# A change to a kernel

A Trainium2 kernel in raw Bass. Each change is traced through the code before it is run; then its result is given, and at the end why.

## The inputs

From the reference program:

~~~python
D_MODEL = 2048
BATCH = 1
SEQ = 256
DEPTH = 1
CHUNK = 64
EPS = 1e-6
NEG_INF = -1e30
D_MIX = D_MODEL
SSD_HEADS = 16
SSD_HEAD_DIM = (D_MIX // 2) // SSD_HEADS
D_SSD = SSD_HEADS * SSD_HEAD_DIM
SSD_GROUPS = 2
D_STATE = 128
CONV_WIDTH = 4
CONV_DIM = D_SSD + 2 * SSD_GROUPS * D_STATE
ATT_HEADS = 16
ATT_KV_HEADS = 2
ATT_HEAD_DIM = (D_MIX - D_SSD) // ATT_HEADS
D_ATT = ATT_HEADS * ATT_HEAD_DIM
D_KV = ATT_KV_HEADS * ATT_HEAD_DIM
WINDOW = 128
WINDOW_CHUNKS = WINDOW // CHUNK
IN_SPLITS = (D_SSD, D_SSD + CONV_DIM, D_SSD + CONV_DIM + SSD_HEADS,
             D_SSD + CONV_DIM + SSD_HEADS + D_ATT,
             D_SSD + CONV_DIM + SSD_HEADS + D_ATT + D_KV)
IN_PROJ_DIM = D_SSD + CONV_DIM + SSD_HEADS + D_ATT + 2 * D_KV
PEER_HEADS = 8
PEER_N_KEYS = 128
PEER_N_EXPERTS = PEER_N_KEYS * PEER_N_KEYS
PEER_QUERY_DIM = 256
PEER_HALF = PEER_QUERY_DIM // 2
PEER_TOPK = 16
PEER_TOKEN_BLOCK = 128
kernel_name = "hybrid_ssd_swa_sink_peer_block"
def setup_inputs(seed: int = 0) -> dict:
    key = jax.random.key(seed)
    ks = jax.random.split(key, 18)
    f32 = jnp.float32
    nl = DEPTH
    def nrm(k, shape, scale):
        return jax.random.normal(k, shape, f32) * scale
    def gain(k, shape):
        return 1.0 + 0.02 * jax.random.normal(k, shape, f32)
    dt0 = jnp.exp(jax.random.uniform(ks[5], (nl, SSD_HEADS), f32, math.log(1e-3), math.log(1e-1)))
    return {
        "x": nrm(ks[0], (BATCH, SEQ, D_MODEL), 1.0),
        "norm1_g": gain(ks[1], (nl, D_MODEL)),
        "w_in": nrm(ks[2], (nl, D_MODEL, IN_PROJ_DIM), D_MODEL ** -0.5),
        "conv_w": nrm(ks[3], (nl, CONV_WIDTH, CONV_DIM), CONV_WIDTH ** -0.5),
        "conv_b": nrm(ks[4], (nl, CONV_DIM), 0.02),
        "dt_bias": dt0 + jnp.log(-jnp.expm1(-dt0)),
        "a_log": jnp.log(jax.random.uniform(ks[6], (nl, SSD_HEADS), f32, 1.0, 16.0)),
        "d_skip": gain(ks[7], (nl, SSD_HEADS)),
        "ssd_norm_g": gain(ks[8], (nl, D_SSD)),
        "attn_sinks": nrm(ks[9], (nl, ATT_HEADS), 0.5),
        "attn_norm_g": gain(ks[10], (nl, D_ATT)),
        "w_out": nrm(ks[11], (nl, D_MIX, D_MODEL), D_MIX ** -0.5),
        "norm2_g": gain(ks[12], (nl, D_MODEL)),
        "peer_wq": nrm(ks[13], (nl, D_MODEL, PEER_HEADS * PEER_QUERY_DIM), D_MODEL ** -0.5),
        "peer_keys": nrm(ks[14], (nl, PEER_HEADS, 2, PEER_N_KEYS, PEER_HALF), PEER_HALF ** -0.5),
        "peer_u": nrm(ks[15], (nl, PEER_N_EXPERTS, D_MODEL), D_MODEL ** -0.5),
        "peer_v": nrm(ks[16], (nl, PEER_N_EXPERTS, D_MODEL), PEER_HEADS ** -0.5),
        "norm_f_g": gain(ks[17], (D_MODEL,)),
    }
def setup_inputs(seed=0):
    import zlib
    import numpy as np
    out = dict(_drawn_inputs(seed))
    spreads = {}
    factors = {'conv_b': 2.71,
     'd_skip': 18.557,
     'ssd_norm_g': 12.06,
     'attn_sinks': 8.0,
     'attn_norm_g': 11.344,
     'norm2_g': 10.62,
     'norm_f_g': 7.97}
    for name, (base, spread) in spreads.items():
        noise = np.random.default_rng([zlib.crc32(name.encode()), seed]).standard_normal(out[name].shape)
        drawn = base * np.exp(spread * noise) if base else spread * noise
        out[name] = __import__('jax').numpy.asarray(drawn.astype(out[name].dtype))
    for name, factor in factors.items():
        out[name] = (out[name] * factor).astype(out[name].dtype)
    return out
~~~

## The kernel

This version passes the check below. Parts that the changes do not touch are left out, as marked.

~~~python
from contextlib import ExitStack
import concourse.bass as bass
from concourse import mybir
F32 = mybir.dt.float32
F32R = mybir.dt.float32r
U32 = mybir.dt.uint32
ALU = mybir.AluOpType
ACT = mybir.ActivationFunctionType
AX = mybir.AxisListType.X
ds = bass.ds
P = 128
T = 256
D = 2048
KT = D // P
TB = T // P
SSD_HEADS, HEAD_DIM, GROUPS = 16, 64, 2
D_SSD = SSD_HEADS * HEAD_DIM
SSD_TILES = D_SSD // P
CONV_W = 4
CONV_TILES = SSD_TILES + 2 * GROUPS
PEER_HEADS, TOPK, N_KEYS = 8, 16, 128
EPS = 1e-6
LOWEST = -3.0e38
BLK = T + P
SPARSE = 64
DENSE = T - SPARSE
SLOTS_HALF = 8
N_IN = 1 + CONV_TILES + 2 + 2 * SSD_TILES
C_DT, C_CONV, C_K, C_V, C_Z = 0, 1, 1 + CONV_TILES, 2 + CONV_TILES, 3 + CONV_TILES
C_Q = C_Z + SSD_TILES
BC_TILES = 2 * GROUPS
C_OUT = N_IN
C_WQ = C_OUT + KT
C_U = C_WQ + 2 * PEER_HEADS
C_V_TAB = C_U + N_KEYS
C_END = C_V_TAB + N_KEYS
ROUTE_STEPS = TB * PEER_HEADS
ROUTE_SPAN = 3
ROUTE_CHUNKS = ROUTE_SPAN * ROUTE_STEPS
ROUTE_BATCHES = 4
BATCH_STEPS = ROUTE_STEPS // ROUTE_BATCHES
# ... lines 42 to 47 stand in the diff
H_PARTS = 4
RING = 4
UNITS = SLOTS_HALF * PEER_HEADS
ROWS = 3
EXPORT = 4
FIRST_UNIT, LAST_UNIT = 8, 122
V_RING = 6
GATE_CHUNKS = 8
GATE_GROUPS = N_KEYS // GATE_CHUNKS
GATE_BUFS = 4
GATE_LOADS = N_KEYS - 1 - 2 * (GATE_GROUPS - 1)
X_T, H_T, Y_T, SQ, XN = (k * KT * T for k in range(5))
_small = {}
_at = 0
for _name, _n in (("ones", P), ("tri", BLK), ("window", BLK), ("g1", KT), ("g_mix", KT), ("g2", KT),
                  ("d_skip", SSD_TILES), ("conv_w", CONV_TILES * CONV_W), ("conv_b", CONV_TILES),
                  ("dt_bias", 1), ("a_log", 1), ("sinks", 2 * SSD_TILES)):
    _small[_name] = (_at, _n)
    _at += _n
SMALL = _at
class Order:
    def __init__(self, eng, sem):
        self.eng, self.sem, self.n, self.here = eng, sem, 0, 0
    def step(self, ins):
        ins.then_inc(self.sem, 1)
        self.n = self.n + 1
        self.here += 1
    def settle(self):
        self.eng.wait_ge(self.sem, self.n)
    def enter(self, i, per):
        self.base, self.per, self.here = self.n, per, 0
        self.n = self.base + i * per
    def leave(self, rounds):
        assert self.here == self.per, (self.here, self.per)
        self.n = self.base + rounds * self.per
def build(nc, x_t, small, id_iota, w_in, w_out, w_q, keys, u_tab, v_tab, g_f, out):
    h_scratch = nc.dram_tensor("h_scratch", (P, KT * DENSE), F32).ap()
    cs_scratch = nc.dram_tensor("cs_scratch", (1, SSD_HEADS * BLK), F32).ap()
    gate_scratch = nc.dram_tensor("gate_scratch", (N_KEYS, P, DENSE), F32).ap()
# ... lines 87 to 90 left out
    with ExitStack() as ctx:
# ... lines 92 to 126 left out
        ps = ctx.enter_context(nc.psum_tensor("ps", [P, 8, 512], F32))
# ... lines 128 to 183 left out
        r_sum = view(ROUTE + 1712, ROUTE_STEPS)
# ... lines 185 to 188 left out
        assert ROUTE >= (ROUTE_CHUNKS + 8) * DENSE and PICKS + 768 <= SCORES
# ... lines 190 to 204 left out
        def sm(name, lo=0, n=None):
            at, size = _small[name]
            return side[:, at + lo:at + lo + (size if n is None else n)]
# ... lines 208 to 222 left out
        lo_part, whole_sum = ([side[:, (2 + 2 * n + k) * T:(3 + 2 * n + k) * T] for k in range(2)] for n in range(2))
# ... lines 224 to 314 left out
        cleared = sem("cleared")
        scattered = [sem(f"scattered{r}") for r in range(ROUTE_STEPS)]
# ... lines 317 to 337 left out
        lo_copied = sem("lo_copied")
        added = sem("added")
# ... lines 340 to 366 left out
        def _(sp):
            def load(c, par, src):
                for half in range(2):
                    s = 2 * par + half
                    if not (isinstance(c, int) and c < 2):
                        sp.wait_ge(lo_done, 2 * c + half - 3)
                    sp.dma_start(slot(raw, s), src[:, half * PIECE:(half + 1) * PIECE]).then_inc(raw_in[s], 16)
            def load_all(tab, first, count, extra=None):
                with sp.Fori(0, count // 2) as i:
                    for j in range(2):
                        load(first + 2 * i + j, (first + j) % 2, tab[2 * i + j])
                        if extra:
                            extra(2 * i + j, (first + j) % 2)
                if count % 2:
                    load(first + count - 1, (first + count - 1) % 2, tab[count - 1])
# ... lines 382 to 385 left out
            def load_half(c, half, src):
                s = 2 * c + half
                sp.dma_start(slot(raw, s), src[:, half * PIECE:(half + 1) * PIECE]).then_inc(raw_in[s], 16)
# ... lines 389 to 407 left out
            def clear(group):
                dst = gate_scratch[ds(ZERO_CHUNKS * group, ZERO_CHUNKS)].rearrange("r c t -> c r t")
                src = zeros.rearrange("p (o t) -> p o t", o=1).broadcast_to([P, ZERO_CHUNKS, DENSE])
                sp.dma_start(dst, src).then_inc(cleared, 16)
# ... lines 412 to 417 left out
            def save_act(g):
                dst = act_scratch[EXPORT * g:EXPORT * (g + 1)].rearrange("r c t -> c r t")
                sp.wait_ge(taken, C_U + EXPORT * (g + 1))
                sp.dma_start(dst, act_out[g % 2].rearrange("p (r t) -> p r t", t=SPARSE)).then_inc(act_saved, 16)
            def load_gates(g):
                if g == 0:
                    for r in range(ROUTE_STEPS):
# ... lines 425 to 427 left out
                src = gate_scratch[GATE_CHUNKS * g:GATE_CHUNKS * (g + 1)].rearrange("r c t -> c r t")
                dst = gate_in[g % GATE_BUFS].rearrange("p (r t) -> p r t", t=DENSE)
                sp.dma_start(dst, src).then_inc(gate_back[g % GATE_BUFS], 16)
            for e in range(N_KEYS):
                load(C_U + e, (C_U + e) % 2, u_tab[e])
# ... lines 433 to 436 left out
            def load_rows(q):
                if q < RING:
                    sp.wait_ge(lo_done, 2 * C_V_TAB + q - RING + 1)
                elif q == RING:
                    sp.wait_ge(used, 2 * C_V_TAB)
                elif q >= V_RING:
# ... lines 443 to 450 left out
            for e in range(3, N_KEYS):
# ... lines 452 to 457 left out
                elif e - 3 < H_PARTS + 2:
                    a = (e - 3 - H_PARTS) * D // 2
                    sp.dma_start(g_last[:, a:a + D // 2], g_f[:, a:a + D // 2]).then_inc(gf_in, 16)
            def store(done, src, lo, hi, q):
                sp.wait_ge(done, 1)
                sp.dma_start(out[lo:hi, q * HALF_D:(q + 1) * HALF_D], src[0:hi - lo]).then_inc(stored, 16)
# ... lines 464 to 470 left out
        def _(pool):
# ... lines 472 to 476 left out
            pool.wait_ge(cleared, 16 * (N_KEYS // ZERO_CHUNKS))
# ... lines 478 to 530 left out
        def _(act):
            def cut_v_high(e):
                for half in range(2):
# ... lines 534 to 536 left out
                    nc.scalar.activation(slot(high, s), v_raw[q % V_RING], ACT.Copy).then_inc(hi_done, 1)
            def cut_high_piece(c, par, half):
                s = 2 * par + half
                act.wait_ge(raw_in[s], 16 * ((c - par) // 2 + 1) if isinstance(c, int) else 8 * (c - par) + 16)
                if not (isinstance(c, int) and c < 2):
                    act.wait_ge(used, 2 * c + half - 3)
                nc.scalar.activation(slot(high, s), slot(raw, s), ACT.Copy).then_inc(hi_done, 1)
            def cut_high(c, par):
                for half in range(2):
                    cut_high_piece(c, par, half)
# ... lines 547 to 553 left out
            nc.scalar.activation(spare, zeros[:, 0:1], ACT.Copy)
            act.wait_ge(gain_in, 16)
            for q in range(4):
                act.wait_ge(x_in[q], 16)
                for kk in range(4 * q, 4 * q + 4):
                    a, b = kk * T, (kk + 1) * T
                    nc.scalar.activation(hi_tile(kk), x_sb[:, a:b], ACT.Copy,
                                         scale=sm("g1", kk, 1)).then_inc(x_hi, 1)
                    if q < 2 and kk % 4 == 1:
                        act.wait_ge(raw_in[q], 16)
                        nc.scalar.activation(dt_part(high, q), dt_part(raw, q), ACT.Copy).then_inc(hi_done, 1)
            act.wait_ge(raw_in[2], 16)
            nc.scalar.activation(first_part(high, 0), first_part(raw, 0), ACT.Copy).then_inc(first_hi, 1)
            nc.scalar.activation(first_part(high, 1), first_part(raw, 1), ACT.Copy).then_inc(hi_done, 1)
            cut_high_piece(1, 1, 1)
# ... lines 569 to 588 left out
            for c in range(4, C_Z):
                cut_high_piece(c + 1, (c + 1) % 2, 0)
                for k in convs(c):
                    first_tap(k)
                cut_high_piece(c + 1, (c + 1) % 2, 1)
# ... lines 594 to 608 left out
            def take_pt(s):
                act.wait_ge(pt_ok, s + 1)
                nc.scalar.activation(prob_t[s % 2], ps[:, 4, :], ACT.Copy).then_inc(pt_out, 1)
            def exps(s):
# ... lines 613 to 615 left out
                for e in range(2):
                    for b, r0, r1, lo, hi in ((0, 0, HALF, 0, HALF), (0, HALF, P, 0, P), (1, 0, P, P, T)):
                        n = 2 * b + e
                        nc.scalar.activation(prob[j][r0:r1, e, lo:hi], ps[r0:r1, 2 + e, lo:hi], ACT.Exp,
# ... lines 620 to 626 left out
            def high_o(s):
                act.wait_ge(o_ok, s + 1)
                n = SSD_TILES + s
                nc.scalar.activation(act2_hi[:, n * T:(n + 1) * T], ps[:, 6, 0:T], ACT.Copy,
                                     scale=sm("g_mix", n, 1)).then_inc(o_hi_ok, 1)
            def cut_one(c, half):
                cut_high_piece(c, c % 2, half)
# ... lines 634 to 644 left out
            def high_y(g):
                act.wait_ge(y_norm, g + 1)
                part = slice(g * half_y, (g + 1) * half_y)
                nc.scalar.activation(act2_hi[:, part], y_sb[:, part], ACT.Copy).then_inc(y_hi, 1)
# ... lines 649 to 673 left out
            take_pt(last)
            high_o(last)
            act.wait_ge(o_lo_ok, SSD_TILES)
            square_o(last)
            cut_one(C_OUT + 2, 1)
            for c in (C_OUT + 3, C_OUT + 4):
                cut_high(c, c % 2)
            def out_tile(m):
                act.wait_ge(taken, C_OUT + m + 1)
                a, b = m * T, (m + 1) * T
                nc.scalar.activation(b_hi[:, a:b], h_sb[:, a:b], ACT.Copy, scale=sm("g2", m, 1)).then_inc(tile_hi, 1)
                if m > 1:
                    act.wait_ge(tile_lo, m - 1)
                nc.scalar.activation(h_sq[m % 2], h_sb[:, a:b], ACT.Square).then_inc(h_squared, 1)
            out_tile(0)
            out_tile(1)
            for m in range(3, KT):
                cut_high(C_OUT + m + 2, (C_OUT + m) % 2)
                out_tile(m - 1)
            out_tile(KT - 1)
            root(1, rs_v[:, 0:T], rs_r[:, 0:T])
            def query_step(m, j):
                if not (isinstance(m, int) and m > KT - 3):
                    cut_high(C_WQ + m + 2, (C_WQ + j) % 2)
                act.wait_ge(tile_ok, m + 1)
                nc.scalar.activation(hi_tile(m), sq_sb[:, ds(m * T, T)], ACT.Copy).then_inc(tile_hi, 1)
            with act.Fori(0, 2) as i:
                for j in range(2):
                    query_step(2 * i + j, j)
            act.wait_ge(h_turned, 1)
            nc.scalar.activation(acc_s[0:SPARSE].rearrange("p (b n) -> p b n", b=4), ps[0:SPARSE, 4:8, :],
                                 ACT.Copy).then_inc(h_tok_ok, 1)
            with act.Fori(2, KT // 2 - 1) as i:
                for j in range(2):
                    query_step(2 * i + j, j)
            cut_high(C_U, C_U % 2)
            for m in range(KT - 2, KT):
                query_step(m, m % 2)
# ... lines 712 to 727 stand in the diff
                at = e % EXPORT * SPARSE
                nc.scalar.activation(act_out[e // EXPORT % 2][:, at:at + SPARSE], src[:, DENSE:T],
                                     ACT.Gelu).then_inc(taken, 1)
            def expert_steps(lo, hi):
                for e in range(lo, hi):
                    expert_step(e)
            def soften(b):
                act.wait_ge(soft_in, b + 1)
                part = pick[2][:, b * BATCH:(b + 1) * BATCH]
                nc.scalar.activation(part, part, ACT.Exp).then_inc(soft_exp, 1)
            expert_steps(0, 2)
            act.wait_ge(h_saved, 16)
            done = 2
            for b in range(ROUTE_BATCHES):
                expert_steps(done, BATCH_CHUNKS * (b + 1) + 2)
                done = BATCH_CHUNKS * (b + 1) + 2
                soften(b)
            def round_w(e, par):
                if e:
                    act.wait_ge(used, 2 * (C_V_TAB + max(e - 2, -1)) + 2)
                nc.scalar.activation(w_t[par][:, W_HI], view(e * DENSE, DENSE), ACT.Copy)
                nc.scalar.activation(w_t[par][:, W_HI2], view(e * DENSE, SPARSE), ACT.Copy).then_inc(wh_ok, 1)
            expert_steps(done, N_KEYS - 1)
            act.wait_ge(gated, GATE_GROUPS - 1)
            round_w(0, C_V_TAB % 2)
            expert_step(N_KEYS - 1)
            for e in range(1, N_KEYS):
                cut_v_high(e)
                if e == 5:
                    act.wait_ge(gated, GATE_GROUPS)
                round_w(e, (C_V_TAB + e) % 2)
                if e == N_KEYS - 3:
                    act.wait_ge(s_summed, 1)
                    nc.scalar.activation(row_in[2][0:SPARSE], acc_s[0:SPARSE], ACT.Square,
                                         accum_out=s_col[0:SPARSE, 0:1]).then_inc(s_squared, 1)
                if e == N_KEYS - 1:
                    act.wait_ge(s_var, 1)
                    nc.scalar.activation(s_col[0:SPARSE, 2:3], s_col[0:SPARSE, 1:2], ACT.Sqrt).then_inc(s_root, 1)
            banks = lambda lo, rows: ps[rows, lo:lo + 2, :]
# ... lines 767 to 769 left out
            for q in range(2):
                nc.scalar.activation(by_bank(low_sb[low_rows, q * HALF_D:(q + 1) * HALF_D]), banks(4 + 2 * q, low_rows),
                                     ACT.Copy).then_inc(low_out, 1)
# ... lines 773 to 786 left out
            nc.scalar.activation(b_out[0][half_rows], b_sq[0][half_rows], ACT.Copy,
# ... lines 788 to 790 left out
            nc.scalar.activation(a_out[0], a_sq[0], ACT.Copy, scale=a_col[:, 4:5]).then_inc(a_left_ok, 1)
        @block.vector
        def _(dve):
# ... lines 794 to 864 left out
            def take_chunk(c):
# ... lines 866 to 870 left out
                elif c < C_K:
# ... lines 872 to 877 left out
            def dt_step(k):
# ... lines 879 to 882 left out
                elif k == 1:
                    V.scalar_tensor_tensor(out=n, in0=x, scalar=-1.0, in1=x, op0=ALU.mult,
                                           op1=ALU.min).then_inc(dt_neg, 1)
                elif k == 2:
                    own.step(V.tensor_scalar(x, x, 0.0, None, ALU.max))
                elif k == 3:
                    dve.wait_ge(dt_exp, 2)
                    own.step(V.tensor_scalar(r, e, 2.0, None, ALU.add))
                elif k == 4:
                    own.step(V.reciprocal(r, r))
                elif k == 5:
                    own.step(V.tensor_tensor(s1, e, r, ALU.mult))
                elif k == 6:
                    own.step(V.tensor_tensor(s2, s1, s1, ALU.mult))
                elif k == 7:
                    own.step(V.tensor_scalar(p, s2, 1.0 / 17, None, ALU.mult))
                elif k < 15:
                    own.step(V.scalar_tensor_tensor(out=p, in0=p, scalar=1.0 / (2 * (15 - k) + 1), in1=s2,
                                                    op0=ALU.add, op1=ALU.mult))
                elif k == 15:
                    own.step(V.scalar_tensor_tensor(out=p, in0=p, scalar=1.0, in1=s1, op0=ALU.add, op1=ALU.mult))
                elif k == 16:
# ... lines 905 to 921 left out
            DT_AT = {5: 0, 6: 3, 7: 9, 8: 15}
# ... lines 923 to 927 left out
            for c in range(4, C_Z):
                first = DT_AT[c] if c in DT_AT else 17
                cut_low_piece(c + 1, (c + 1) % 2, 0)
                if first < 17:
                    dt_step(first)
                cut_low_piece(c + 1, (c + 1) % 2, 1)
                if first < 17:
                    dt_step(first + 1)
                take_chunk(c - 1)
                if c in (5, 6, 7):
                    dt_step(first + 2)
                for k in convs(c):
                    own.step(tap(k, 1))
                    if c in (6, 7):
                        dt_step(first + 3)
                    own.settle()
                    own.step(tap(k, 2))
                    if c in (6, 7):
                        dt_step(first + 4)
                    own.settle()
                    tap(k, 3).then_inc(conv_ok, 1)
                    if c in (6, 7):
                        dt_step(first + 5)
# ... lines 951 to 967 left out
            def seg(h, p):
                if h > 1:
                    dve.wait_ge(m_ok, h - 1)
                for b, (lo, hi) in enumerate(((0, T), (T, BLK))):
                    ins = V.tensor_scalar(expo[p][:, lo:hi], cs_all[:, h * BLK + lo:h * BLK + hi],
# ... lines 973 to 1053 left out
            def gate_y(lo, hi):
                dve.wait_ge(z_ok, 1 if lo == 0 else 2)
                dve.wait_ge(y_out, SSD_HEADS)
                y = y_sb[:, lo * T:hi * T]
                V.tensor_tensor(y, y, view(QZ + (SSD_TILES + lo) * T, (hi - lo) * T), ALU.mult).then_inc(mix_ok, 1)
# ... lines 1059 to 1065 left out
            def roots_begin(src, n, width):
                v, i = rq_v[:, 0:n], rq_i[:, 0:n]
                own.step(V.tensor_scalar(v, src, 1.0 / width, EPS, ALU.mult, ALU.add))
# ... lines 1069 to 1085 left out
            def norm_y(lo, hi):
                dve.wait_ge(rows_ok, 1)
                for kk in range(lo, hi):
# ... lines 1089 to 1201 left out
                V.tensor_copy(dst[:, :, ds(m * N_KEYS, N_KEYS)],
                              ps[:, 2 + j, 0:TB * N_KEYS].rearrange("p (b n) -> p b n", b=TB)).then_inc(score_out, 1)
            def query_step(m, j):
                start = isinstance(m, int)
                if not (start and m < 2):
                    dve.wait_ge(score_ok, m - 1)
                take(C_WQ + m, (C_WQ + j) % 2, q_t[j], rs_r[:, 0:T])
                if not (start and m > KT - 2):
                    cut_low(C_WQ + m + 2, (C_WQ + j) % 2)
                if not (start and m == 0):
                    score_take(m - 1, 1 - j)
                V.scalar_tensor_tensor(out=sq_sb[:, ds(m * T, T)], in0=h_sb[:, ds(m * T, T)],
                                       scalar=side[:, ds(_small["g2"][0] + m, 1)], in1=rs_r[:, 0:T],
                                       op0=ALU.mult, op1=ALU.mult).then_inc(tile_ok, 1)
                if not (start and m == 0):
                    tile_low(m - 1)
            for m in range(2):
                query_step(m, m)
            own.step(V.memset(acc_s[SPARSE:], 0.0))
            with dve.Fori(1, KT // 2 - 1) as i:
                for j in range(2):
                    query_step(2 * i + j, j)
            for m in range(KT - 2, KT):
                query_step(m, m % 2)
            score_take(KT - 1, 1)
            tile_low(KT - 1)
            dve.wait_ge(score_out, 2 * PEER_HEADS)
            dve.wait_ge(consts_in, 16)
            iota16 = iota[:, 0:TOPK].rearrange("p (o a) -> p o a", o=1).broadcast_to([P, TOPK, TOPK])
            def best(src, spare, vals, idx, k):
                if k == 0:
                    own.step(V.max(vals[:, 0:8], src))
                elif k == 1:
                    own.step(V.max_index(idx[:, 0:8], vals[:, 0:8], src))
                    own.step(V.match_replace(spare, vals[:, 0:8], src, LOWEST))
                elif k == 2:
                    own.step(V.max(vals[:, 8:16], spare))
                else:
# ... lines 1240 to 1247 stand in the diff
                    k = ROUTE_SPAN * rr + 1 + n // 2
                    cut_low_piece(C_U + 2 * ROUTE_SPAN * i + k, (C_U + k) % 2, n % 2)
                own.step(V.tensor_copy(r_s.rearrange("p s n -> p (s n)"), big[:, ds(scores, 2 * N_KEYS)]))
                own.settle()
                for k in range(4):
                    met()
# ... lines 1254 to 1259 stand in the diff
                own.step(V.tensor_copy(r_ixf, r_ix))
                va = r_v[:, 0:TOPK].rearrange("p (a o) -> p a o", o=1).broadcast_to([P, TOPK, TOPK])
                vb = r_v[:, TOPK:2 * TOPK].rearrange("p (o b) -> p o b", o=1).broadcast_to([P, TOPK, TOPK])
                own.step(V.tensor_tensor(r_c.rearrange("p (a b) -> p a b", a=TOPK), va, vb, ALU.add))
                own.settle()
                for k in range(4):
                    met()
                    best(r_c, r_c2, r_tv, r_tp, k)
                    if k == 1:
                        cut(2)
                    own.settle()
                cut(3)
                own.step(V.tensor_scalar(r_ab[0], r_tp, 4, None, ALU.logical_shift_right))
                own.step(V.tensor_scalar(r_ab[1], r_tp, TOPK - 1, None, ALU.bitwise_and))
                own.step(V.tensor_copy(big[:, ds(PICKS + 512 + r * TOPK, TOPK)], r_tv))
                own.settle()
                for s in range(2):
                    own.step(V.tensor_tensor(r_eq[s], iota16, r_ab[s].rearrange("p (k o) -> p k o", o=1).broadcast_to(
                        [P, TOPK, TOPK]), ALU.is_equal))
                own.settle()
                for s in range(2):
                    own.step(V.tensor_tensor(r_eq[s], r_eq[s], r_ixf[:, s * TOPK:(s + 1) * TOPK].rearrange(
                        "p (o a) -> p o a", o=1).broadcast_to([P, TOPK, TOPK]), ALU.mult))
                cut(4)
                own.settle()
                for s in range(2):
# ... lines 1286 to 1296 stand in the diff
            r_top, r_total = r_sum[:, 0:BATCH_STEPS], r_sum[:, BATCH_STEPS:2 * BATCH_STEPS]
            def center(b):
                cols = slice(b * BATCH, (b + 1) * BATCH)
                part = by_head(pick[2][:, cols])
                own.step(V.tensor_copy(r_top, part[:, :, 0:1].rearrange("p s k -> p (s k)")))
                own.step(V.scalar_tensor_tensor(out=pick[0][:, cols], in0=pick[0][:, cols], scalar=float(N_KEYS),
                                                in1=pick[1][:, cols], op0=ALU.mult, op1=ALU.add))
                own.settle()
                V.tensor_tensor(part, part, wide(r_top), ALU.subtract).then_inc(soft_in, 1)
            def share(b):
                cols, hs = slice(b * BATCH, (b + 1) * BATCH), slice(2 * b, 2 * b + 2)
                by_block = lambda t: t[:, cols].rearrange("p (h b k) -> p b h k", b=TB, k=TOPK)
                first = lambda t: t[:, 2 * b * TOPK:2 * (b + 1) * TOPK].rearrange("p (h k) -> p h k", k=TOPK)
                experts = by_block(pick[0])
                own.step(V.tensor_scalar(first(cells_sb), experts[:, 0], float(DENSE), r_row, ALU.mult, ALU.add))
                for dst in (half_ix, swap_ix):
                    own.step(V.tensor_scalar(dst[:, hs, 0, :], experts[:, 1], route_sc[:, 0:1], route_sc[:, 1:2],
                                             ALU.mult, ALU.add))
                dve.wait_ge(soft_exp, b + 1)
                own.step(V.tensor_reduce(r_total, by_head(pick[2][:, cols]), AX, ALU.add))
                own.settle()
                own.step(V.reciprocal(r_total, r_total))
                own.settle()
                part = by_block(pick[2])
                per_head = r_total.rearrange("p (h b o) -> p b h o", b=TB, o=1)
                own.step(V.tensor_tensor(first(gates_sb), part[:, 0], per_head[:, 0].broadcast_to([P, 2, TOPK]), ALU.mult))
                for dst in (half_v, swap_v):
                    ins = V.tensor_tensor(dst[:, hs, 1, :], part[:, 1], per_head[:, 1].broadcast_to([P, 2, TOPK]), ALU.mult)
                ins.then_inc(picks_ok, 1)
            own.step(V.tensor_tensor(r_diag, ident, iota, ALU.mult))
            own.settle()
            own.step(V.tensor_reduce(r_row, r_diag, AX, ALU.add))
            own.step(V.memset(route_sc[0:SPARSE, 0:1], float(DENSE)))
            own.step(V.memset(route_sc[SPARSE:, 0:1], 1.0))
            own.step(V.memset(route_sc[SPARSE:, 1:2], 0.0))
            own.settle()
            own.step(V.tensor_scalar(route_sc[0:SPARSE, 1:2], r_row[0:SPARSE], float(P), None, ALU.add))
# ... lines 1334 to 1355 stand in the diff
                dve.wait_ge(gate_back[g % GATE_BUFS], 16 * (g // GATE_BUFS + 1))
# ... lines 1357 to 1363 stand in the diff
                            ALU.mult, ALU.add).then_inc(cell_ok, 1)
            for e in range(N_KEYS - 55, N_KEYS):
                cut_low_piece(C_U + e, (C_U + e) % 2, 0)
# ... lines 1367 to 1375 stand in the diff
                if n % per == 0:
                    dve.wait_ge(cell_in[b], 16 * per)
                    part = unit_cols(share_sb[:, :])[:, 2 * b:2 * b + 2]
                    own.step(V.tensor_tensor(part, part, half_v[:, 2 * b:2 * b + 2, 1, SLOTS_HALF:], ALU.mult))
                    own.settle()
                if n:
                    dve.wait_ge(row_used, n)
                else:
                    dve.wait_ge(h_tok_ok, 1)
                dve.wait_ge(rows_in[n % ROWS], 16 * (n // ROWS + 1))
                V.scalar_tensor_tensor(out=acc_s, in0=row_in[n % ROWS], scalar=share_sb[:, n:n + 1], in1=acc_s,
                                       op0=ALU.mult, op1=ALU.add).then_inc(row_used, 1)
            def weights(e, par):
                dve.wait_ge(wh_ok, e + 1)
                V.tensor_tensor(w_t[par][:, W_LO], view(e * DENSE, DENSE), w_t[par][:, W_HI].bitcast(F32),
                                ALU.subtract).then_inc(wl_ok, 1)
            weights(0, C_V_TAB % 2)
            span = LAST_UNIT - FIRST_UNIT
            unit = 0
            half_s = slice(0, SPARSE)
            for e in range(1, N_KEYS):
                par = (C_V_TAB + e) % 2
                cut_v_low(e)
                weights(e, par)
                if e == 1:
                    gate_group(GATE_GROUPS - 1)
                if unit < UNITS and (e - FIRST_UNIT + 1) * UNITS >= (unit + 1) * span:
                    sparse_unit(unit)
                    unit += 1
                if e == N_KEYS - 5:
                    dve.wait_ge(half_moved, 16)
                    V.tensor_tensor(acc_s[half_s], acc_s[half_s], row_in[1][half_s], ALU.add).then_inc(s_summed, 1)
                if e == N_KEYS - 2:
                    dve.wait_ge(s_squared, 1)
                    V.tensor_scalar(s_col[half_s, 1:2], s_col[half_s, 0:1], 1.0 / D, EPS, ALU.mult, ALU.add).then_inc(s_var, 1)
            assert unit == UNITS
            dve.wait_ge(gf_in, 16 * 2)
            dve.wait_ge(s_root, 1)
            newton(s_col[half_s, 1:2], s_col[half_s, 2:3])
# ... lines 1415 to 1447 left out
        def _(pe):
            mm = nc.tensor.matmul
            READY_AT = {0: 8, 8: 14, 14: 15, 15: 16}
            def product(c, par, midway=None, ins_hi=None, ins_lo=None, ready=None, late=None,
                        paired=False):
                early = isinstance(c, int) and c < 6
                if early and c > 3:
                    pe.wait_ge(taken, c - 3)
                elif not early:
                    pe.wait_ge(taken, c - 1)
                cols = SSD_HEADS if early and c == C_DT else P
                acc = ps[0:cols, c + 2 if early and c in (2, 3) else par, 0:T]
                src_hi, src_lo = (hi_tile, lo_tile) if ins_hi is None else (ins_hi, ins_lo)
                for half in range(2):
                    s = 2 * par + half
                    first = early and c == 1 and half == 0
                    if first:
                        pe.wait_ge(first_lo, 1)
                    else:
                        pe.wait_ge(lo_done, 2 * c + half + 1)
                    for k in range(8):
                        kk = 8 * half + k
                        if first and k == 4:
                            pe.wait_ge(lo_done, 3)
                        if ready is not None and kk in READY_AT:
                            pe.wait_ge(tile_lo, ready + READY_AT[kk])
                        if kk == KT - 2 and late:
                            late()
                        if early and c == 0:
                            pe.wait_ge(x_lo, kk + 1)
                        a_hi, a_lo = src_hi(kk), src_lo(kk)
                        wh = high[:, s * PIECE + k * P:s * PIECE + k * P + cols]
                        wl = low[:, s * PIECE + k * P:s * PIECE + k * P + cols]
                        if paired:
                            mm(ps[:, par, :], wh, both_tiles(kk), start=(kk == 0), stop=(kk == KT - 1),
                               skip_group_check=True)
                        else:
                            mm(acc, wh, a_hi, start=(kk == 0), stop=False)
                            mm(acc, wh, a_lo, start=False, stop=False)
                        ins = mm(acc, wl, a_hi, start=False, stop=(kk == KT - 1), skip_group_check=paired)
                    ins.then_inc(used, 1)
                    if midway and half == 0:
                        midway()
            def sum_tiles(bank, lo, tiles, src, start=True, stop=True):
                for n, t in enumerate(tiles):
                    ins = mm(ps[:, bank, lo:lo + T], sm("ones"), src[:, t * T:(t + 1) * T],
# ... lines 1494 to 1542 left out
            product(0, 0)
            product(1, 1)
            product(2, 0, sum_x)
            product(3, 1)
            product(4, 0)
            turn_dt()
            product(5, 1)
            with pe.Fori(3, 5) as i:
                for j in range(2):
                    product(2 * i + j, j)
            cumulate()
            product(10, 0)
            c_by_b()
            product(11, 1)
            product(12, 0)
            turn_cs()
            turn_x(0)
            product(C_K, C_K % 2)
            turn_x(1)
            product(C_V, C_V % 2)
# ... lines 1563 to 1575 left out
            for s in range(SSD_TILES):
                if s:
                    y_of(s - 1)
                product(C_Z + s, (C_Z + s) % 2)
# ... lines 1580 to 1604 left out
            def mix_v(s):
# ... lines 1606 to 1610 left out
                for n, (lo, hi) in enumerate(((0, P), (P, P + HALF), (P + HALF, T))):
                    for e in range(2):
                        ins = mm(dst[e][:, lo:hi], v_tok[:, n * P + e * HEAD_DIM:n * P + (e + 1) * HEAD_DIM],
                                 prob_t[s % 2][:, e * T + lo:e * T + hi], start=True, stop=True)
                ins.then_inc(o_ok, 1)
            def part(c, half, ks, acc, srcs, first, last):
                s = 2 * (c % 2) + half
                for k in ks:
# ... lines 1619 to 1622 left out
                    mm(acc, wh, a_hi, start=first and k == 0, stop=False, skip_group_check=True)
# ... lines 1624 to 1626 left out
            def means(at, srcs):
                for n, src in enumerate(srcs):
                    for tb in range(TB):
                        ins = mm(ps[:, 5, at + n * TB + tb:at + n * TB + tb + 1], src[:, tb * P:(tb + 1) * P],
# ... lines 1631 to 1637 left out
            product(C_Q, C_Q % 2)
# ... lines 1639 to 1700 left out
            def o_means():
                pe.wait_ge(o_summed, last)
                means(2 * TB, [o_sum])
            def o_spread():
                pe.wait_ge(roots_ok, 2)
                spread(TB)
            out_product(2, o_means)
            out_product(3, o_spread)
            for m in range(4, KT):
                out_product(m)
            query = dict(ins_hi=plain(b_hi), ins_lo=plain(b_lo))
            def sum_h():
                pe.wait_ge(h_summed, 1)
                sum_tiles(7, 0, [0], h_sum).then_inc(summed, 1)
            product(C_WQ, C_WQ % 2, ready=0, late=sum_h, **query)
            pe.wait_ge(keys_in, 16)
            def scores(m, j):
                pe.wait_ge(taken, C_WQ + 1 + m)
                if not (isinstance(m, int) and m < 2):
                    pe.wait_ge(score_out, m - 1)
                for tb in range(TB):
                    ins = mm(ps[:, 2 + j, tb * N_KEYS:(tb + 1) * N_KEYS], q_t[j][:, tb * P:(tb + 1) * P],
                             big[:, ds(CONV_IN + m * N_KEYS, N_KEYS)], start=True, stop=True)
                ins.then_inc(score_ok, 1)
            for j in range(2):
                product(C_WQ + 1 + j, (C_WQ + 1 + j) % 2, **query)
                scores(j, j)
            pe.wait_ge(var_ok, 2)
            for k in range(KT):
                ins = nc.tensor.transpose(ps[0:SPARSE, 4 + k // 4, k % 4 * P:(k % 4 + 1) * P],
                                          h_sb[:, k * T + DENSE:(k + 1) * T], ident)
            ins.then_inc(h_turned, 1)
            with pe.Fori(1, PEER_HEADS - 1) as i:
                for j in range(2):
                    product(C_WQ + 1 + 2 * i + j, (C_WQ + 1 + j) % 2, **query)
                    scores(2 * i + j, j)
            product(C_U - 1, (C_U - 1) % 2, **query)
            scores(2 * PEER_HEADS - 2, 0)
# ... lines 1739 to 1747 stand in the diff
            def table_piece(par, hf):
                s = 2 * par + hf
                return [[t[:, s * PIECE + n * 512:s * PIECE + (n + 1) * 512] for n in range(2)] for t in (high, low)]
            def narrow_rows(par, hf, start=False, stop=False):
                vh, vl = table_piece(par, hf)
                w = w_t[par]
                acc = [ps[:, 4 + 2 * hf + n, :] for n in range(2)]
                for n in range(2):
                    mm(acc[n], w[:, DENSE:DENSE + 2 * SPARSE], vh[n], start=start, stop=False, skip_group_check=True)
                for n in range(2):
                    ins = mm(acc[n][0:SPARSE], w[:, B_TOK], vl[n], start=False, stop=stop, skip_group_check=True)
                return ins
            def wide_rows(par, hf, start=False, stop=False):
                vh, vl = table_piece(par, hf)
                w = w_t[par]
                wh, wl = w[:, A_TOK], w[:, DENSE + 2 * SPARSE:]
                acc = [ps[:, 2 * hf + n, :] for n in range(2)]
                for n in range(2):
                    mm(acc[n], wh, vh[n], start=start, stop=False, skip_group_check=True)
                for n in range(2):
                    mm(acc[n], wh, vl[n], start=False, stop=False, skip_group_check=True)
                for n in range(2):
                    ins = mm(acc[n], wl, vh[n], start=False, stop=stop, skip_group_check=True)
                return ins
            def expert_rows(e, par, start=False):
                c = C_V_TAB + e
                pe.wait_ge(wl_ok, e + 1)
                for hf in range(2):
                    pe.wait_ge(lo_done, 2 * c + hf + 1)
                    narrow_rows(par, hf, start=start)
                    if start and hf == 0:
                        pe.wait_ge(taken, C_V_TAB)
                    wide_rows(par, hf, start=start).then_inc(used, 1)
            for j in range(2):
                expert_rows(j, (C_V_TAB + j) % 2, start=(j == 0))
            def expert_pairs(lo, hi):
                with pe.Fori(lo, hi) as i:
                    for j in range(2):
                        expert_rows(2 * i + j, (C_V_TAB + j) % 2)
# ... lines 1787 to 1882 left out
~~~

## The check

Each version is built for the chip and then run in the instruction-level simulator with its race detector on. The run must end, and the outputs must be finite and agree with the reference within bounds. A version can fail by a data race, a semaphore race, a deadlock, NaN or inf, wrong values, a read of memory that it has not written, or a refusal by the build. The simulator fills memory that was never written with NaN and refuses most reads of bytes that still belong to an earlier tile.

## Change 1, to the kernel above

~~~diff
--- before.py
+++ after.py
@@ -42,6 +42,10 @@
 BATCH_CHUNKS = ROUTE_SPAN * BATCH_STEPS
 BATCH = BATCH_STEPS * TOPK
 PAIRED = ROUTE_CHUNKS + 4
+def is_paired(e):
+    return e >= PAIRED or (e < ROUTE_CHUNKS and e % ROUTE_SPAN == ROUTE_SPAN - 1)
+def pairs_before(e):
+    return ROUTE_STEPS + e - PAIRED if isinstance(e, int) and e >= PAIRED else e // ROUTE_SPAN
 ZERO_CHUNKS = 4
 WARM = 8
 PIECE = 1024
@@ -712,16 +716,21 @@
             act.wait_ge(taken, C_U)
             def expert_step(e):
                 c, par = C_U + e, (C_U + e) % 2
-                if e + 1 < N_KEYS:
+                if 0 < e <= ROUTE_CHUNKS and is_paired(e - 1):
+                    cut_high_piece(c + 1, 1 - par, 1)
+                elif e + 1 < N_KEYS:
                     cut_high(c + 1, 1 - par)
                 else:
                     cut_v_high(0)
                 act.wait_ge(used, 2 * c + 2)
                 src = ps[:, par, 0:T]
-                if e >= PAIRED:
-                    nc.scalar.activation(lo_part[e % 2], ps[:, par, T:2 * T], ACT.Copy).then_inc(lo_copied, 1)
-                    act.wait_ge(added, e - PAIRED + 1)
-                    src = whole_sum[e % 2]
+                if is_paired(e):
+                    n = pairs_before(e)
+                    nc.scalar.activation(lo_part[n % 2], ps[:, par, T:2 * T], ACT.Copy).then_inc(lo_copied, 1)
+                    if e < ROUTE_CHUNKS:
+                        cut_high_piece(c + 2, par, 0)
+                    act.wait_ge(added, n + 1)
+                    src = whole_sum[n % 2]
                 nc.scalar.activation(view(e * DENSE, DENSE), src[:, 0:DENSE], ACT.Gelu)
                 if e % EXPORT == 0 and e >= 2 * EXPORT:
                     act.wait_ge(act_saved, 16 * (e // EXPORT - 1))
@@ -1240,8 +1249,11 @@
                     own.step(V.max_index(idx[:, 8:16], vals[:, 8:16], spare))
             def met():
                 V.memset(r_mark, 0.0)
+            def add_parts(n, par, k):
+                dve.wait_ge(lo_copied, n + 1)
+                V.tensor_tensor(whole_sum[k], ps[:, par, 0:T], lo_part[k], ALU.add).then_inc(added, 1)
             PER = 27
-            def route(i, rr):
+            def route(i, rr, add=True):
                 r = 2 * i + rr
                 scores = SCORES + (rr * PEER_HEADS + i) * 2 * N_KEYS
                 def cut(n):
@@ -1254,6 +1266,8 @@
                     for s in range(2):
                         best(r_s[:, s], r_s2[:, s], r_v[:, s * TOPK:(s + 1) * TOPK], r_ix[:, s * TOPK:(s + 1) * TOPK], k)
                     if k == 1:
+                        if add:
+                            add_parts(r - 1, (C_U + ROUTE_SPAN * rr - 1) % 2, (rr - 1) % 2)
                         cut(0)
                     own.settle()
                 cut(1)
@@ -1286,11 +1300,11 @@
                     own.step(V.tensor_reduce(big[:, ds(PICKS + s * 256 + r * TOPK, TOPK)], r_eq[s], AX, ALU.add))
                 cut(5)
                 own.settle()
-            def route_pairs(lo, hi):
+            def route_pairs(lo, hi, first=False):
                 with dve.Fori(lo, hi) as i:
                     own.enter(i - lo, 2 * PER)
                     for rr in range(2):
-                        route(i, rr)
+                        route(i, rr, add=not (first and rr == 0))
                 own.leave(hi - lo)
             by_head = lambda t: t.rearrange("p (s k) -> p s k", k=TOPK)
             wide = lambda t: t.rearrange("p (s o) -> p s o", o=1).broadcast_to([P, BATCH_STEPS, TOPK])
@@ -1334,22 +1348,22 @@
             own.step(V.tensor_copy(route_sc[0:SPARSE, 2:3], r_row[0:SPARSE]))
             own.step(V.tensor_scalar(route_sc[SPARSE:, 2:3], r_row[SPARSE:], float(SPARSE), None, ALU.subtract))
             pairs = BATCH_STEPS // 2
-            route_pairs(0, pairs)
+            dve.wait_ge(cleared, 16 * (N_KEYS // ZERO_CHUNKS))
+            route_pairs(0, 1, first=True)
+            route_pairs(1, pairs)
             for b in range(1, ROUTE_BATCHES):
                 center(b - 1)
                 route_pairs(pairs * b, pairs * b + 1)
                 share(b - 1)
                 route_pairs(pairs * b + 1, pairs * (b + 1))
             center(ROUTE_BATCHES - 1)
-            def add_parts(e, par, k):
-                dve.wait_ge(lo_copied, e - PAIRED + 1)
-                V.tensor_tensor(whole_sum[k], ps[:, par, 0:T], lo_part[k], ALU.add).then_inc(added, 1)
             def cut_pairs(lo, hi, paired=False):
                 with dve.Fori(lo // 2, hi // 2) as i:
                     for j in range(2):
                         cut_low(C_U + 1 + 2 * i + j, (C_U + 1 + j) % 2)
                         if paired:
-                            add_parts(2 * i + j, (C_U + j) % 2, j)
+                            add_parts(ROUTE_STEPS - PAIRED + 2 * i + j, (C_U + j) % 2, j)
+            add_parts(ROUTE_STEPS - 1, (C_U + ROUTE_CHUNKS - 1) % 2, (ROUTE_STEPS - 1) % 2)
             cut_pairs(ROUTE_CHUNKS, ROUTE_CHUNKS + 4)
             share(ROUTE_BATCHES - 1)
             def gate_group(g):
@@ -1357,7 +1371,6 @@
                 dve.wait_ge(taken, C_U + GATE_CHUNKS * (g + 1))
                 part = view(g * GATE_COLS, GATE_COLS)
                 V.tensor_tensor(part, part, gate_in[g % GATE_BUFS], ALU.mult).then_inc(gated, 1)
-            dve.wait_ge(cleared, 16 * (N_KEYS // ZERO_CHUNKS))
             cut_pairs(PAIRED, N_KEYS - 56, paired=True)
             dve.wait_ge(swapped, 32 * ROUTE_BATCHES)
             V.tensor_scalar(unit_cols(cell_ix[:, :]), half_ix[:, :, 0, SLOTS_HALF:], float(SPARSE), route_sc[:, 2:3],
@@ -1367,9 +1380,9 @@
                 if e - 1 >= GATE_LOADS and (e - 1 - GATE_LOADS) % 2 == 0:
                     gate_group((e - 1 - GATE_LOADS) // 2)
                 cut_low_piece(C_U + e, (C_U + e) % 2, 1)
-                add_parts(e - 1, (C_U + e - 1) % 2, (e - 1) % 2)
+                add_parts(pairs_before(e - 1), (C_U + e - 1) % 2, (e - 1) % 2)
             cut_v_low(0)
-            add_parts(N_KEYS - 1, (C_U + N_KEYS - 1) % 2, (N_KEYS - 1) % 2)
+            add_parts(pairs_before(N_KEYS - 1), (C_U + N_KEYS - 1) % 2, (N_KEYS - 1) % 2)
             per = UNITS // ROUTE_BATCHES
             def sparse_unit(n):
                 b = n // per
@@ -1739,9 +1752,11 @@
             scores(2 * PEER_HEADS - 1, 1)
             product(C_U, C_U % 2, ready=KT)
             product(C_U + 1, (C_U + 1) % 2)
-            with pe.Fori(1, PAIRED // 2) as i:
-                for j in range(2):
-                    product(C_U + 2 * i + j, (C_U + j) % 2)
+            with pe.Fori(0, ROUTE_STEPS // 2) as i:
+                for j in range(2 * ROUTE_SPAN):
+                    product(C_U + 2 + 2 * ROUTE_SPAN * i + j, (C_U + j) % 2, paired=j % ROUTE_SPAN == 0)
+            for e in range(2 + ROUTE_CHUNKS, PAIRED):
+                product(C_U + e, (C_U + e) % 2)
             with pe.Fori(PAIRED // 2, N_KEYS // 2) as i:
                 for j in range(2):
                     product(C_U + 2 * i + j, (C_U + j) % 2, paired=True)
~~~

### Trace

1. Hunks in order.
 - Helpers `is_paired` and `pairs_before`.
 - ACT `expert_step`: splits the `cut_high` of some chunks into halves, and moves the indices of `lo_part`, `lo_copied`, `added` and `whole_sum` from `e` to pair number n.
 - DVE `add_parts` is defined earlier and takes n. `route` calls it at k == 1, and `route_pairs` gains `first`.
 - DVE: the `cleared` wait moves in front of the routes. The first `route_pairs` is split, one `add_parts` follows `center(3)`, and later calls take n.
 - PE: the loop over U chunks 2..51 becomes 8 trips of 6 products, two of them paired (banks 0 and 1, all 512 columns), plus chunks 50 and 51.

2. Do the three engines agree on which chunks are paired? ROUTE_STEPS = 2·8 = 16, ROUTE_CHUNKS = 48 and PAIRED = 52. PE pairs `j % ROUTE_SPAN == 0`, so e = 2+6i and 5+6i: 2, 5, ..., 44, 47. `e % 3 == 2` below 48 gives the same 16. The last trip ends at e = 2+42+5 = 49. `range(50, 52)` follows, then i = 26 gives e = 52. Parity is `(C_U + j) % 2`, and 2+6i is even, so it agrees with ACT's `(C_U + e) % 2`.

3. Pair numbers. ACT: e = 2 gives 0, 47 gives 15, 52 gives 16, 127 gives 91. DVE `route`: r = 1 adds n = 0, with e = 3r-1 = 2. Its bank argument `ROUTE_SPAN * rr - 1` is 2 for rr = 1, even. For r = 2, rr = 0, it is -1, odd, and e = 5. Buffer `(rr - 1) % 2` is 0 and 1, equal to n % 2. After the routes n = 15, bank parity 47, buffer 1. In `cut_pairs`, 16-52+52 = 16 with k = j = 0. The Python tail uses (e-1) % 2, which equals n % 2 because n = e-37. Every n from 0 to 91 is added once and in order, so `added` matches ACT's `n + 1`.

4. High cuts: is any half skipped or doubled? Step 1 cuts chunk 2. Step 2 cuts chunk 3, then `cut_high_piece(c + 2, par, 0)` cuts 4 half 0. Step 3 sees `is_paired(2)` and cuts 4 half 1. Step 4 cuts 5. Step 47 cuts 48 and 49 half 0; step 48 cuts 49 half 1, admitted by `e <= ROUTE_CHUNKS`. Step 49 cuts 50, and from 53 on `e <= ROUTE_CHUNKS` is false. `hi_done` keeps its piece order. The early half needs `used` at 2(c+2)-3 = 2c+1, and `act.wait_ge(used, 2 * c + 2)` has already passed, so the overwritten slot is free.

5. Can ACT and DVE wait on each other? Before route r, DVE has cut low chunks through 3r, as `cut` covers 3r+1 to 3r+3. Its add waits for ACT step 3r-1, which needs product 3r-1, whose low cut is done. That step also cuts high 3r before the copy. Then DVE adds, and only after that does `cut(0)` need high 3r+1 half 0, which ACT gives before its `added` wait. High 3r+1 half 1 comes in step 3r, after `added`, and DVE asks for it in `cut(1)`, also after the add. This ring turns.

6. The soften points. ACT runs steps through 13 and then waits for `soft_in` 1. Step 11 (n = 3) needs route 4, which follows `center(0)`; `center` waits for nothing of ACT. Step 14 (n = 4) follows the soften, whose input is already given, and is added in route 5; `share(0)` comes after that. At the end, step 47 waits for `added` 16, given after `center(3)`; step 50 follows `soften(3)`, and `cut_pairs(48, 52)` asks for high 51 only then. No cycle appears.

7. SP's side. Load of chunk 3r+1 half 0 waits for `lo_done` 2(3r+1)-3, which is chunk 3r-1 half 0, cut already. But a paired step 4g+3, such as 11, now needs chunk 13 half 0 before its `taken`, and `save_act(2)` waits for that `taken` on SP. Whether SP loads chunk 13 first is in left-out lines, so no fault follows from it.

8. PSUM. A paired product writes columns 256 to 511 of bank 0 or 1 as well. Scores use 2 and 3, the turned h uses 4 to 7. ACT reads the upper half after `used`; DVE reads the lower after `lo_copied`; the next product in that bank waits for `taken` c-1, posted after the Gelus that waited for `added`. No two engines meet in one bank. On accumulation, the Trainium skill's PSUM page says a first matmul clears the bits of the whole bank. The paired start covers all 512 columns, and the later `wl` products add to the low 256. The following unpaired product starts afresh in the low 256, and ACT reads the upper columns only at paired steps, so stale upper columns are never read.

9. Buffers. `lo_part` is side 512 to 1023 and `whole_sum` 1024 to 1535. They now go live at e = 2 instead of 52. Small constants total 1030 columns, so window, g2 (928 to 943) and the sinks tail are overwritten. Last g2 reader is DVE `query_step(15)`, which posts `tile_ok`; ACT waits for it before any expert step. Window and sinks belong to attention, finished before. `ones` (0 to 127) stays clear. Reuse two pairs on: ACT's rewrite of `lo_part` follows `added`, and DVE's rewrite of `whole_sum` follows a `lo_copied` issued after the old Gelus, with later products' `taken` between.

10. The moved `cleared` wait. It stands before the first DVE write of `whole_sum` (route 1), so a zero source lying there would have been read out. ACT's `lo_part` write has no `cleared` wait of its own, in the old order at 52 as now. Could the wait hang? It needs 32 clears; the calls are left out. `ds(ZERO_CHUNKS * group, ...)` takes a loop index, which suits the rolled weight loads (16 + 16 chunks) ahead of the unrolled U loop. Nothing printed makes a clear depend on the routes.

11. Counter bookkeeping. `met` and `add_parts` do not call `own.step`, so PER = 27 holds with or without the add, also for `first`. The same-engine results are protected by `own.settle`. Of the add's operands, `lo_part` comes from ACT through `lo_copied` and the low half of the bank from PE, whose `used` ACT has waited for before the copy; its VectorE inputs are one PSUM and one SBUF tensor, within the limit of one PSUM input given by the Trainium skill's PSUM page.

12. Weighing: indices, parities, counts, bank use and the ACT/DVE ring all close. The riskiest new access is the early write to `whole_sum` over side columns, closed by the moved `dve.wait_ge(cleared, ...)`. The remaining doubts are left-out placements (other tenants of side, SP's `save_act`). The forecast is that the version passes.

Verdict before the run: it passes the check (chance of passing: 79 in 100).

### Result

The version passed the check. It also gave the right result on a Trainium2 chip.

## Why change 1 passed

A near version deadlocked:

~~~text
DeadlockException: Deadlock detected!
simulate(): machine quiescent with 14 timeline(s) still parked — deadlock:
  Core 0: ACT waits for DVE, DVE waits for ACT.
  The program has branches, so an instruction said to be still to come may never run.
  Core 0: ACT is stuck at I-3431 (Activation, kernel.py:730): added (Sem237) is 0 and must be >= 1. DVE I-7239 (TensorTensor, kernel.py:1250) would add 1, but comes 9 instructions after I-7226, where DVE is stuck; 73 more instructions would add to it.
  Core 0: DVE is stuck at I-7226 (TensorTensor, kernel.py:804): 
~~~

From that version to this one:

~~~diff
--- before.py
+++ after.py
@@ -717,5 +717,7 @@
             def expert_step(e):
                 c, par = C_U + e, (C_U + e) % 2
-                if e + 1 < N_KEYS:
+                if 0 < e <= ROUTE_CHUNKS and is_paired(e - 1):
+                    cut_high_piece(c + 1, 1 - par, 1)
+                elif e + 1 < N_KEYS:
                     cut_high(c + 1, 1 - par)
                 else:
@@ -726,4 +728,6 @@
                     n = pairs_before(e)
                     nc.scalar.activation(lo_part[n % 2], ps[:, par, T:2 * T], ACT.Copy).then_inc(lo_copied, 1)
+                    if e < ROUTE_CHUNKS:
+                        cut_high_piece(c + 2, par, 0)
                     act.wait_ge(added, n + 1)
                     src = whole_sum[n % 2]
@@ -1263,9 +1267,9 @@
                         best(r_s[:, s], r_s2[:, s], r_v[:, s * TOPK:(s + 1) * TOPK], r_ix[:, s * TOPK:(s + 1) * TOPK], k)
                     if k == 1:
+                        if add:
+                            add_parts(r - 1, (C_U + ROUTE_SPAN * rr - 1) % 2, (rr - 1) % 2)
                         cut(0)
                     own.settle()
                 cut(1)
-                if add:
-                    add_parts(r - 1, (C_U + ROUTE_SPAN * rr - 1) % 2, (rr - 1) % 2)
                 own.step(V.tensor_copy(r_ixf, r_ix))
                 va = r_v[:, 0:TOPK].rearrange("p (a o) -> p a o", o=1).broadcast_to([P, TOPK, TOPK])
@@ -1360,7 +1364,6 @@
                         if paired:
                             add_parts(ROUTE_STEPS - PAIRED + 2 * i + j, (C_U + j) % 2, j)
-            cut_pairs(ROUTE_CHUNKS, ROUTE_CHUNKS + 2)
             add_parts(ROUTE_STEPS - 1, (C_U + ROUTE_CHUNKS - 1) % 2, (ROUTE_STEPS - 1) % 2)
-            cut_pairs(ROUTE_CHUNKS + 2, ROUTE_CHUNKS + 4)
+            cut_pairs(ROUTE_CHUNKS, ROUTE_CHUNKS + 4)
             share(ROUTE_BATCHES - 1)
             def gate_group(g):
~~~

The easiest place to break is the ring between ACT and DVE at each paired chunk. On ACT, chunk 2 stops at `act.wait_ge(added, n + 1)`. In route 1, `cut(0)` and `cut(1)` take the two halves of chunk 4, whose high part ACT finishes only in step 3, after that wait. `add_parts(r - 1, ...)` now stands before `cut(0)`, so the add needs only `lo_copied`, which ACT posts before waiting.

The near version issued the add after `cut(1)`. Its message fits: ACT waits for `added`, which is 0 and must reach 1, and DVE is stuck at I-7226, nine instructions before the add I-7239. I-7226 is likely the low cut of chunk 4 half 0, since `cut(1)` would lie directly before the add; the text of that line is not printed.

The same ring stood at the tail. `cut_pairs(ROUTE_CHUNKS, ROUTE_CHUNKS + 2)` asked for chunks 49 and 50 before add 15, while ACT in step 47 waited for `added` 16. That second stop was never reached, so it is not run; the add now comes first.

The rule comes from the code: an add that ACT awaits must precede, on DVE's queue, any cut whose high half ACT issues after that wait.

The trace in hindsight. The forecast was right. Step 5 decided it: the add depends on the copy alone, and the halves of chunk 3r+1 are asked for afterwards. Step 6 covers the tail by noting that step 47's `added` 16 is given after `center(3)`. Recounted, the pair numbers 0 to 91, the order of high pieces, the 1030 small columns and the `lo_done` value 2(3r+1)-3 agree with the code. Steps 7 and 10 rested on left-out lines: the place of `save_act` among SP's loads, and the placement of `zeros` and of the clears. The pass settles both for the simulator, and the chip run gave the right result.

To carry over. When one engine's step gains a wait on a partial sum from another, check that the awaited add stands, on the other engine's in-order queue, ahead of every operation needing data that the first engine issues after its wait, at the loop's tail as well as inside it.
